# A change to a kernel

A Trainium2 kernel in raw Bass. Each change is traced through the code before it is run; then its result is given, and at the end why.

## The inputs

From the reference program:

~~~python
D_MODEL = 1024
BATCH = 1
SEQ = 128
DEPTH = 2
DEC_BATCH = 1
DEC_SEQ = 512
PAST_LEN = 128
GRID_W = 64
EPS = 1e-6
GLA_HEADS = 4
GLA_DK = 64
GLA_DV = 128
GLA_LOWRANK = 16
GLA_TAU = 16.0
GLA_CHUNK = 64
GLA_QK = GLA_HEADS * GLA_DK
GLA_V = GLA_HEADS * GLA_DV
POOL_GROUPS = 4
POOL_GROUP_DIM = 128
POOL_WINDOWS = (2, 4, 8, 16)
POOL_DIM = POOL_GROUPS * POOL_GROUP_DIM
IN0_DIM = 2 * GLA_QK + 2 * GLA_V + 2 * GLA_LOWRANK + POOL_DIM
MIX0_DIM = GLA_V + POOL_DIM
ATT_HEADS = 16
ATT_KV_HEADS = 4
ATT_HD = 64
ATT_WINDOW = 128
ATT_BLOCK = 128
ROPE_THETA = 10000.0
IN1_DIM = (ATT_HEADS + 2 * ATT_KV_HEADS) * ATT_HD
PEER_HEADS = 8
PEER_NKEYS = 128
PEER_N = PEER_NKEYS * PEER_NKEYS
PEER_QDIM = 256
PEER_HALF = PEER_QDIM // 2
PEER_TOPK = 16
PEER_TOK_BLOCK = 128
kernel_name = 'hybrid_flow_ctx_prefix_step'
~~~

The reference program's inputs, by name, type and shape:

~~~text
x_prompt: float32 [1, 128, 1024]
x_sample: float32 [1, 512, 1024]
state_l0_gla: float32 [1, 2, 4, 64, 128]
cache_l1_k: float32 [1, 128, 4, 64]
cache_l1_v: float32 [1, 128, 4, 64]
c: float32 [1, 1024]
c_ctx: float32 [1024]
l0_w_mod: float32 [1024, 6144]
l0_b_mod: float32 [6144]
l0_norm1: float32 [1024]
l0_w_in: float32 [1024, 2080]
l0_w_alpha_f: float32 [16, 256]
l0_b_alpha_f: float32 [256]
l0_w_alpha_b: float32 [16, 256]
l0_b_alpha_b: float32 [256]
l0_gla_norm: float32 [128]
l0_pool_w: float32 [4, 128, 128]
l0_pool_scale: float32 [512]
l0_w_out: float32 [1024, 1024]
l0_norm2: float32 [1024]
l0_peer_wq: float32 [1024, 2048]
l0_peer_keys: float32 [8, 2, 128, 128]
l0_peer_u: float32 [16384, 1024]
l0_peer_v: float32 [16384, 1024]
l1_w_mod: float32 [1024, 6144]
l1_b_mod: float32 [6144]
l1_norm1: float32 [1024]
l1_w_in: float32 [1024, 1536]
l1_q_norm: float32 [64]
l1_k_norm: float32 [64]
l1_sink: float32 [16]
l1_w_out: float32 [1024, 1024]
l1_norm2: float32 [1024]
l1_peer_wq: float32 [1024, 2048]
l1_peer_keys: float32 [8, 2, 128, 128]
l1_peer_u: float32 [16384, 1024]
l1_peer_v: float32 [16384, 1024]
~~~

## The kernel

This version passes the check below. Parts that the changes do not touch are left out, as marked.

~~~python
from contextlib import ExitStack
import numpy as np
import concourse.bass as bass
from concourse import mybir
F32 = mybir.dt.float32
I32 = mybir.dt.int32
U32 = mybir.dt.uint32
U8 = mybir.dt.uint8
ALU = mybir.AluOpType
ACT = mybir.ActivationFunctionType
AX = mybir.AxisListType
P = 128
D = 1024
DK = D // P
PROMPT_TILES = 1
LATENT_TILES = 4
TILES = PROMPT_TILES + LATENT_TILES
# ... lines 18 to 20 left out
QK = HEADS0 * DKH
VW = HEADS0 * DV
LOWRANK = 16
POOL_WINDOWS = (2, 4, 8, 16)
IN0 = 2 * QK + 2 * VW + 2 * LOWRANK + VW
Q0, K0, V0, R0, Z0, PIN0 = 0, QK, 2 * QK, 2 * QK + VW, 2 * QK + 2 * VW, 2 * QK + 2 * VW + 2 * LOWRANK
LEVELS = 7
QH, KVH, HD = 16, 4, 64
IN1 = (QH + 2 * KVH) * HD
GRID_W = 64
PH, NKEYS, TOPK = 8, 128, 16
# ... lines 32 to 37 stand in the diff
    sums = np.zeros((2, LEVELS + 1, P, P), np.float32)
    masks = np.zeros((2, LEVELS, P, P), np.float32)
    for lv in range(LEVELS):
        m = P >> (lv + 1)
        mid = x // (2 * m) * 2 * m + m
# ... lines 43 to 59 left out
    for v, (first, last) in enumerate(((1, 1), (1, 0), (0, 0), (0, 1))):
# ... lines 61 to 74 left out
def rope_constants():
    half = HD // 2
# ... lines 77 to 83 left out
    shape = (LATENT_TILES, P, HD)
# ... lines 85 to 93 left out
class Core:
    def __init__(self, nc, a, block, meeting):
        self.nc, self.a, self.block, self.meeting, self.meetings = nc, a, block, meeting, 0
        self.bg = None
        self.cleared = []
    def meet(self, clear=()):
# ... lines 100 to 104 left out
        def _(act):
            act.drain().then_inc(meeting, 1)
            act.wait_ge(meeting, 4 * n)
        @self.block.vector
        def _(dve):
            dve.drain().then_inc(meeting, 1)
            dve.wait_ge(meeting, 4 * n)
        @self.block.tensor
        def _(pe):
            pe.drain().then_inc(meeting, 1)
            pe.wait_ge(meeting, 4 * n)
        @self.block.sync
        def _(sp):
            sp.drain().then_inc(meeting, 1)
            sp.wait_ge(meeting, 4 * n)
            for sem in clear:
                sp.sem_clear(sem)
        for sem in self.cleared:
            nc.release_semaphore(sem)
        self.cleared = list(clear)
class Stage:
    def __init__(self, core, tag, units=0, rate=None):
        self.core, self.tag, self.stack, self.sems = core, tag, ExitStack(), []
        self.units = units
        self.rate, self.on_pe = rate if rate else (0.0, None)
    def __enter__(self):
        self.stack.__enter__()
        self.base = self.core.bg.goal if self.core.bg else 0
# ... lines 133 to 141 left out
    def tick(self, name, eng, unit):
        if self.core.bg and self.rate:
            self.core.bg.upto(name, eng, self.base + int(unit * self.rate))
    def sb(self, name, shape, dt=F32):
        return self.stack.enter_context(self.core.nc.sbuf_tensor(f"{self.tag}_{name}", shape, dt))
    def ps(self, name, shape):
        return self.stack.enter_context(self.core.nc.psum_tensor(f"{self.tag}_{name}", shape, F32))
    def sem(self, name):
        self.sems.append(self.core.nc.alloc_semaphore(f"{self.tag}_{name}"))
        return self.sems[-1]
class Order:
    def __init__(self, eng, sem):
        self.eng, self.sem, self.n = eng, sem, 0
    def __call__(self, ins):
        ins.then_inc(self.sem, 1)
        self.n += 1
        self.eng.wait_ge(self.sem, self.n)
# ... lines 159 to 162 left out
def modulation_stage(core, layer, tag, rate=None):
    nc, a = core.nc, core.a
    CH, WSLOTS = 512, 2
    CHUNKS = MODW // CH
    with Stage(core, tag, CHUNKS, rate) as s:
# ... lines 168 to 173 left out
        cond_in = s.sem("cond_in")
        b_in = [s.sem(f"b_in{i}") for i in range(2)]
        w_in = [s.sem(f"w_in{i}") for i in range(WSLOTS)]
        stored = [s.sem(f"stored{i}") for i in range(2)]
        exp_done, dve_order, silu_done = s.sem("exp_done"), s.sem("dve_order"), s.sem("silu_done")
        mm_done, add_done = s.sem("mm_done"), s.sem("add_done")
        block = core.block
        @block.sync
        def _(sp):
# ... lines 183 to 189 stand in the diff
                    sp.wait_ge(add_done, n - 1)
                    sp.dma_start(core.env["mods"][:, layer * MODW + (n - 2) * CH:layer * MODW + (n - 1) * CH],
                                 m[:, n % 2, :]).then_inc(stored[n % 2], 16)
# ... lines 193 to 199 stand in the diff
            for i in range(2):
                sp.wait_ge(stored[i], CHUNKS // 2 * 16)
        @block.scalar
        def _(act):
            act.wait_ge(cond_in, 32)
            nc.scalar.activation(gate[:], cond[:], ACT.Exp, scale=-1.0).then_inc(exp_done, 1)
            for n in range(CHUNKS):
                s.tick("scalar", act, n + 1)
        @block.vector
        def _(dve):
            order = Order(dve, dve_order)
            dve.wait_ge(exp_done, 1)
            order(nc.vector.tensor_scalar_add(gate[:], gate[:], 1.0))
            order(nc.vector.reciprocal(gate[:], gate[:]))
            nc.vector.tensor_tensor(act_c[:], cond[:], gate[:], ALU.mult).then_inc(silu_done, 1)
            for n in range(CHUNKS):
                dve.wait_ge(mm_done, n + 1)
                dve.wait_ge(b_in[n % 2], n // 2 * 16 + 16)
                nc.vector.tensor_tensor(m[:, n % 2, :], m[:, n % 2, :], ps[0:2, n % 2, :], ALU.add).then_inc(add_done, 1)
                s.tick("vector", dve, n + 1)
        @block.tensor
        def _(pe):
            pe.wait_ge(silu_done, 1)
            for n in range(CHUNKS):
                pe.wait_ge(w_in[n % WSLOTS], n // WSLOTS * 16 + 16)
                if n >= 2:
                    pe.wait_ge(add_done, n - 1)
                for k in range(DK):
                    mm = nc.tensor.matmul(ps[0:2, n % 2, :], act_c[:, k, :], w[:, n % WSLOTS, k, :],
                                          start=(k == 0), stop=(k == DK - 1))
                mm.then_inc(mm_done, 1)
                s.tick("tensor", pe, n + 1)
def load_stage(core):
    nc, a, env = core.nc, core.a, core.env
    with Stage(core, "load") as s:
        loaded = s.sem("loaded")
        block = core.block
        @block.sync
        def _(sp):
            sp.dma_start(env["x"][:, 0, :], a["x_prompt"].rearrange("o p d -> p (o d)")).then_inc(loaded, 16)
            sp.dma_start(env["x"][:, 1:TILES, :], a["x_sample"].rearrange("o (t p) d -> p (o t) d", p=P)).then_inc(loaded, 16)
            sp.dma_start(env["ident"][:], a["k_ident"]).then_inc(loaded, 16)
            sp.wait_ge(loaded, 48)
def norm_stage(core, tag, tiles, layer, norm, which, hT, rate=None):
    nc, a, env = core.nc, core.a, core.env
    x, h, ident = env["x"], env["h"], env["ident"]
    c = cond_of(tiles)
    NT = len(tiles)
    base = layer * MODW + which * 3 * D
    with Stage(core, tag, NT, rate) as s:
        gain = s.sb("gain", [P, D])
        ma = s.sb("scale", [P, D])
        mb = s.sb("shift", [P, D])
        junk = s.sb("junk", [P, D])
        ss = s.sb("ss", [P, NT])
        ps = s.ps("ps", [P, 2, D])
        mod_in, sq_done, mean_done, sqrt_done = s.sem("mod_in"), s.sem("sq_done"), s.sem("mean_done"), s.sem("sqrt_done")
        dve_order, act_order, h_done, tr_done, hT_done = (s.sem("dve_order"), s.sem("act_order"), s.sem("h_done"),
                                                          s.sem("tr_done"), s.sem("hT_done"))
        block = core.block
        @block.sync
        def _(sp):
            sp.dma_start(gain[:], broadcast_row(norm)).then_inc(mod_in, 16)
            sp.dma_start(ma[:], broadcast_row(env["mods"][c, base + D:base + 2 * D])).then_inc(mod_in, 16)
            sp.dma_start(mb[:], broadcast_row(env["mods"][c, base:base + D])).then_inc(mod_in, 16)
        @block.scalar
        def _(act):
# ... lines 267 to 274 left out
            for i in range(NT):
                act.wait_ge(tr_done, i + 1)
                nc.scalar.activation(hT[:, :, i * P:(i + 1) * P],
                                     ps[:, i % 2, :].rearrange("p (k n) -> p k n", k=DK), ACT.Copy).then_inc(hT_done, 1)
                s.tick("scalar", act, i + 1)
        @block.vector
        def _(dve):
            order = Order(dve, dve_order)
            dve.wait_ge(mod_in, 48)
            order(nc.vector.scalar_tensor_tensor(ma[:], ma[:], 1.0, gain[:], ALU.add, ALU.mult))
            dve.wait_ge(sq_done, 1)
            nc.vector.tensor_scalar(ss[:], ss[:], 1.0 / D, EPS, ALU.mult, ALU.add).then_inc(mean_done, 1)
            dve.wait_ge(sqrt_done, 1)
            order(nc.vector.reciprocal(ss[:], ss[:]))
            for i, t in enumerate(tiles):
                order(nc.vector.scalar_tensor_tensor(h[:, t, :], x[:, t, :], ss[:, i:i + 1], ma[:], ALU.mult, ALU.mult))
                nc.vector.tensor_tensor(h[:, t, :], h[:, t, :], mb[:], ALU.add).then_inc(h_done, 1)
                s.tick("vector", dve, i + 1)
        @block.tensor
        def _(pe):
            for i, t in enumerate(tiles):
                pe.wait_ge(h_done, i + 1)
                if i >= 2:
                    pe.wait_ge(hT_done, i - 1)
                for k in range(DK):
                    mm = nc.tensor.transpose(ps[:, i % 2, k * P:(k + 1) * P], h[:, t, k * P:(k + 1) * P], ident[:])
                mm.then_inc(tr_done, 1)
                s.tick("tensor", pe, i + 1)
def projection_stage(core, tag, NT, hT, w_dram, n_out, chunk, out, rate=None):
    nc = core.nc
    n_chunks = n_out // chunk
    with Stage(core, tag, n_chunks * NT, rate) as s:
        w = s.sb("w", [P, 2, DK, chunk])
        ps = s.ps("ps", [P, 4, 512])
# ... lines 309 to 321 stand in the diff
                pe.wait_ge(w_in[n % 2], n // 2 * 16 + 16)
                for t in range(NT):
                    i = n * NT + t
                    if i >= 4:
                        pe.wait_ge(out_done, i - 3)
                    for k in range(DK):
                        mm = nc.tensor.matmul(ps[:, i % 4, 0:chunk], hT[:, k, t * P:(t + 1) * P], w[:, n % 2, k, :],
                                              start=(k == 0), stop=(k == DK - 1))
                    mm.then_inc(mm_done, 1)
                    s.tick("tensor", pe, i + 1)
        @block.scalar
        def _(act):
            for n in range(n_chunks):
                for t in range(NT):
                    i = n * NT + t
                    act.wait_ge(mm_done, i + 1)
                    nc.scalar.activation(out[:, t, n * chunk:(n + 1) * chunk], ps[:, i % 4, 0:chunk],
                                         ACT.Copy).then_inc(out_done, 1)
                    s.tick("scalar", act, i + 1)
        @block.vector
        def _(dve):
            for i in range(n_chunks * NT):
                if s.rate:
                    dve.wait_ge(mm_done, i + 1)
                s.tick("vector", dve, i + 1)
def output_stage(core, tag, tiles, layer, rows, w_dram, rate=None):
    nc, env = core.nc, core.env
    x, ident = env["x"], env["ident"]
    c = cond_of(tiles)
    NT = len(tiles)
    base = layer * MODW + 2 * D
    with Stage(core, tag, 2 * NT, rate) as s:
        w = s.sb("w", [P, DK, D])
        g = s.sb("gate", [P, D])
        rT = s.sb("rT", [P, min(2, NT), DK, P])
        tmp = s.sb("tmp", [P, D])
        pt = s.ps("pt", [P, D])
        po = s.ps("po", [P, 2, D])
        w_in, g_in, tr_done, rT_done = s.sem("w_in"), s.sem("g_in"), s.sem("tr_done"), s.sem("rT_done")
        mm_done, gated, added = s.sem("mm_done"), s.sem("gated"), s.sem("added")
# ... lines 362 to 368 stand in the diff
            def turn(t):
                if t:
                    pe.wait_ge(rT_done, t)
                for k in range(DK):
                    mm = nc.tensor.transpose(pt[:, k * P:(k + 1) * P], rows[:, tiles[t], k * P:(k + 1) * P], ident[:])
                mm.then_inc(tr_done, 1)
            turn(0)
            pe.wait_ge(w_in, 16)
# ... lines 377 to 390 left out
        def _(act):
            for t in range(NT):
                act.wait_ge(tr_done, t + 1)
                if t >= 2:
                    act.wait_ge(mm_done, t - 1)
                nc.scalar.activation(rT[:, t % 2], pt[:].rearrange("p (k n) -> p k n", k=DK),
                                     ACT.Copy).then_inc(rT_done, 1)
                s.tick("scalar", act, 2 * t + 1)
                s.tick("scalar", act, 2 * t + 2)
        @block.vector
        def _(dve):
            dve.wait_ge(g_in, 16)
            for t in range(NT):
                s.tick("vector", dve, 2 * t + 1)
                dve.wait_ge(mm_done, t + 1)
                if t:
                    dve.wait_ge(added, t)
                nc.vector.tensor_tensor(tmp[:], po[:, t % 2, :], g[:], ALU.mult).then_inc(gated, 1)
                dve.wait_ge(gated, t + 1)
                xt = x[:, tiles[t], :]
                nc.vector.tensor_tensor(xt, xt, tmp[:], ALU.add).then_inc(added, 1)
                s.tick("vector", dve, 2 * t + 2)
def decay_stage(core, tag, tiles, pr, la, st, wsum_key, rate=None):
    nc, a, env = core.nc, core.a, core.env
    NT = len(tiles)
    prompt = cond_of(tiles) == 0
    with Stage(core, tag, NT, rate) as s:
# ... lines 418 to 426 left out
        wz_clear, wz_in, st_in, st_out = s.sem("wz_clear"), s.sem("wz_in"), s.sem("st_in"), s.sem("st_out")
        zt_tr, zt_done, z_mm, l_done, la_done = (s.sem(n) for n in ("zt_tr", "zt_done", "z_mm", "l_done", "la_done"))
        k_mm, kx_done, ku_done, b_mm, eb_done, c_mm, c_done = (
            s.sem(n) for n in ("k_mm", "kx_done", "ku_done", "b_mm", "eb_done", "c_mm", "c_done"))
        act_order, dve_order = s.sem("act_order"), s.sem("dve_order")
        block = core.block
        @block.sync
        def _(sp):
# ... lines 435 to 437 left out
            sp.dma_start(wz[2 * LOWRANK:, 0:QK], a["l0_b_alpha_f"].unsqueeze(0)).then_inc(wz_in, 16)
            sp.dma_start(wz[2 * LOWRANK:, QK:2 * QK], a["l0_b_alpha_b"].unsqueeze(0)).then_inc(wz_in, 16)
# ... lines 440 to 451 left out
        def _(pe):
            pe.wait_ge(wz_in, 80)
            def decays(t):
                if t:
                    pe.wait_ge(zt_done, t)
                nc.tensor.transpose(pz[0:2 * LOWRANK, 0:P], pr[:, t, Z0:Z0 + 2 * LOWRANK], env["ident"][:]).then_inc(zt_tr, 1)
# ... lines 458 to 518 left out
        def _(dve):
# ... lines 520 to 523 left out
            def decays(t):
                dve.wait_ge(l_done, t + 1)
                nc.vector.scalar_tensor_tensor(la[:, t, :], pl[:], 0.0, u[:], ALU.min, ALU.subtract).then_inc(la_done, 1)
            decays(0)
            for t in range(NT):
# ... lines 529 to 532 left out
                nc.vector.tensor_tensor(ku[:], kx[:], k_rows, ALU.mult).then_inc(ku_done, 1)
# ... lines 534 to 550 left out
def gla_stage(core, tag, tiles, pr, la, st, mix, rate=None):
    nc, a, env = core.nc, core.a, core.env
    NT = len(tiles)
    latent = cond_of(tiles) == 1
    HALVES = 2
    UN = NT * HALVES
    SL = LEVELS + 1
    BATCH = 4
    BATCHES = -(-(1 + 2 * LEVELS) // BATCH)
    SC = 1 + 2 * LEVELS
    with Stage(core, tag, UN * BATCHES, rate) as s:
# ... lines 562 to 575 left out
        pscore = s.ps("pscore", [P, 2, BATCH, P])
# ... lines 577 to 579 left out
        const_in, tr_done, qkT_done, d_mm, e_done, qe_done, ke_done = (
            s.sem(n) for n in ("const_in", "tr_done", "qkT_done", "d_mm", "e_done", "qe_done", "ke_done"))
        score_mm, score_used, o_mm, sq_done, mean_done, sqrt_done, r_exp, mix_done = (
            s.sem(n) for n in ("score_mm", "score_used", "o_mm", "sq_done", "mean_done", "sqrt_done", "r_exp", "mix_done"))
        dve_order = s.sem("dve_order")
        block = core.block
        @block.sync
        def _(sp):
            sp.dma_start(wsum[:], a["k_level_sums"]).then_inc(const_in, 16)
            sp.dma_start(wide_mask, a["k_level_masks"].rearrange("p d l n -> p (d l n)")).then_inc(const_in, 16)
            sp.dma_start(gn[:], broadcast_row(a["l0_gla_norm"])).then_inc(const_in, 16)
        @block.tensor
        def _(pe):
            pe.wait_ge(const_in, 48)
            for n in range(UN):
                t, half = divmod(n, HALVES)
# ... lines 596 to 599 left out
                        mm = nc.tensor.transpose(pt[:, j, :], pr[:, t, j * P:(j + 1) * P], env["ident"][:])
# ... lines 601 to 610 left out
                for jb in range(BATCHES):
# ... lines 612 to 622 left out
                    for j in range(jb * BATCH, min(SC, (jb + 1) * BATCH)):
                        for hh in range(2):
                            lo = 64 * hh
                            if j == 0:
                                keys, queries = qkT[lo:lo + 64, 2 + half, :], qkT[lo:lo + 64, half, :]
                            else:
                                d, lv = divmod(j - 1, LEVELS)
                                keys, queries = ke[lo:lo + 64, d, lv, :], qe[lo:lo + 64, d, lv, :]
# ... lines 631 to 646 left out
        def _(act):
            for n in range(UN):
                t, half = divmod(n, HALVES)
# ... lines 650 to 671 left out
        def _(dve):
# ... lines 673 to 675 left out
            for n in range(UN):
                t, half = divmod(n, HALVES)
# ... lines 678 to 718 left out
def pool_stage(core, tag, tiles, pr, mix, rate=None):
    nc, a = core.nc, core.a
    NT = len(tiles)
    G = len(POOL_WINDOWS)
    with Stage(core, tag, NT, rate) as s:
# ... lines 724 to 728 left out
        py = s.ps("py", [P, 2, VW])
        const_in, d_mm, d_done, y_mm, y_done = (s.sem(n) for n in ("const_in", "d_mm", "d_done", "y_mm", "y_done"))
        block = core.block
        @block.sync
        def _(sp):
            sp.dma_start(band[:], a["k_pool"]).then_inc(const_in, 16)
            sp.dma_start(pw[:], a["l0_pool_w"].rearrange("g i o -> i g o")).then_inc(const_in, 16)
            sp.dma_start(psc[:], broadcast_row(a["l0_pool_scale"])).then_inc(const_in, 16)
        @block.tensor
        def _(pe):
            pe.wait_ge(const_in, 48)
            for t in range(NT):
                first, last = t == 0, t == NT - 1
# ... lines 742 to 761 left out
        def _(act):
            for t in range(NT):
                act.wait_ge(d_mm, t + 1)
                if t >= 2:
                    act.wait_ge(y_mm, t - 1)
                nc.scalar.activation(dT[:, t % 2], pd[:, t % 2], ACT.Copy).then_inc(d_done, 1)
                s.tick("scalar", act, t + 1)
        @block.vector
        def _(dve):
            dve.wait_ge(const_in, 48)
            for t in range(NT):
                dve.wait_ge(y_mm, t + 1)
                nc.vector.tensor_tensor(mix[:, tiles[t], VW:], py[:, t % 2, :], psc[:], ALU.mult).then_inc(y_done, 1)
                s.tick("vector", dve, t + 1)
def qk_stage(core, tag, tiles, which, pr, qT, kT, vc, rate=None):
    nc, a, env = core.nc, core.a, core.env
    NT = len(which)
# ... lines 779 to 783 left out
    with Stage(core, tag, 2 * NT, rate) as s:
# ... lines 785 to 794 left out
        normed, kd_done, q_tr, k_tr, q_done, k_done, dve_order = (
            s.sem(n) for n in ("normed", "kd_done", "q_tr", "k_tr", "q_done", "k_done", "dve_order"))
        block = core.block
# ... lines 798 to 813 left out
        def _(act):
            for t, own in enumerate(which):
# ... lines 816 to 821 left out
                nc.scalar.activation(qT[:, own], pq[:], ACT.Copy, scale=HD ** -0.5).then_inc(q_done, 1)
# ... lines 823 to 830 left out
        def _(dve):
            order = Order(dve, dve_order)
            dve.wait_ge(const_in, 32 if prompt else 80 if cache else 48)
            for t, lt in enumerate(which):
# ... lines 835 to 839 left out
                nc.vector.tensor_scalar(ss[:], ss[:], 1.0 / HD, EPS, ALU.mult, ALU.add).then_inc(mean_done, 1)
# ... lines 841 to 875 left out
                        mm = nc.tensor.transpose(pq[:, j, :], pr[:, which[t], j * P:(j + 1) * P], env["ident"][:])
# ... lines 877 to 880 left out
                    mm = nc.tensor.transpose(pk[:, j, :], kd[:, j].rearrange("p u d -> p (u d)"), env["ident"][:])
# ... lines 882 to 885 left out
def attention_stage(core, tag, tiles, which, pr, qT, kT, vc, rows, rate=None):
    nc, a, env = core.nc, core.a, core.env
    NT = len(tiles)
# ... lines 889 to 900 left out
    with Stage(core, tag, UN, rate) as s:
# ... lines 902 to 908 left out
        pscore = s.ps("pscore", [P, 2, 4 * P])
        ptr = s.ps("ptr", [P, 2, 4, P])
        po = s.ps("po", [P, QH, HD])
        const_in, s_mm, max_done, neg_done, exp_done, tr_done, pT_done, o_mm, es_done, row_done, dve_order = (
            s.sem(n) for n in ("const_in", "s_mm", "max_done", "neg_done", "exp_done", "tr_done", "pT_done", "o_mm",
                               "es_done", "row_done", "dve_order"))
        block = core.block
        @block.sync
        def _(sp):
            sp.dma_start(win[:], a["k_window"]).then_inc(const_in, 16)
            sp.dma_start(sink[:], broadcast_row(a["l1_sink"])).then_inc(const_in, 16)
            sp.wait_ge(const_in, 32)
        @block.tensor
        def _(pe):
            def scores(n):
# ... lines 924 to 926 left out
                keys, _ = keys_of(t)
# ... lines 928 to 937 left out
                mm.then_inc(s_mm, 1)
            def turn(n):
                keys, _ = keys_of(which[n // QH])
                pe.wait_ge(exp_done, n + 1)
# ... lines 942 to 944 left out
                    mm = nc.tensor.transpose(ptr[:, n % 2, j, :], sc[:, n % 2, j * P:(j + 1) * P], env["ident"][:])
                mm.then_inc(tr_done, 1)
            def values(n):
                i, head = divmod(n, QH)
                g = head // (QH // KVH)
                keys, _ = keys_of(which[i])
# ... lines 951 to 966 left out
        def _(act):
            for n in range(UN):
# ... lines 969 to 973 left out
                nc.scalar.activation(sc[:, n % 2, 0:w], sc[:, n % 2, 0:w], ACT.Exp, bias=mx[:, n % 2:n % 2 + 1],
                                     accum_out=den[:, t % 2, head:head + 1]).then_inc(exp_done, 1)
# ... lines 976 to 980 left out
        def _(dve):
            order = Order(dve, dve_order)
            dve.wait_ge(const_in, 32)
            for n in range(UN + 2):
                if n < UN:
                    t, head = divmod(n, QH)
                    keys, m0 = keys_of(which[t])
                    w = len(keys) * P
                    dve.wait_ge(s_mm, n + 1)
# ... lines 990 to 997 left out
                    nc.vector.tensor_scalar(mx[:, n % 2:n % 2 + 1], mx[:, n % 2:n % 2 + 1], -1.0, None,
                                            ALU.mult).then_inc(neg_done, 1)
                if n >= 1 and n <= UN:
                    u = n - 1
                    keys, _ = keys_of(which[u // QH])
# ... lines 1003 to 1005 left out
                    nc.vector.tensor_copy(pT[:, u % 2, 0:len(keys), :], ptr[:, u % 2, 0:len(keys), :]).then_inc(pT_done, 1)
                if n >= 2 and (n - 2) % QH == QH - 1:
                    t = (n - 2) // QH
                    dve.wait_ge(o_mm, (t + 1) * QH)
                    dve.wait_ge(es_done, (t + 1) * QH)
                    order(nc.vector.tensor_tensor(den[:, t % 2], den[:, t % 2], es[:, t % 2], ALU.add))
                    order(nc.vector.reciprocal(den[:, t % 2], den[:, t % 2]))
                    nc.vector.tensor_tensor(rows[:, tiles[which[t]], :].rearrange("p (h d) -> p h d", d=HD), po[:],
# ... lines 1014 to 1020 stand in the diff
    tok = NT * P
    with Stage(core, tag, HC, rate) as s:
        w = s.sb("w", [P, SLOTS_W, DK, P])
        pq = s.ps("pq", [P, 2, 512])
# ... lines 1025 to 1037 stand in the diff
                pe.wait_ge(w_in[n % SLOTS_W], n // SLOTS_W * 16 + 16)
                if n >= 2:
                    pe.wait_ge(qT_done, n - 1)
                for k in range(DK):
                    mm = nc.tensor.matmul(pq[:, n % 2, 0:tok], w[:, n % SLOTS_W, k, :], hT[:, k, :], start=(k == 0), stop=(k == DK - 1))
                mm.then_inc(q_mm, 1)
                s.tick("tensor", pe, n + 1)
        @block.scalar
        def _(act):
            for n in range(HC):
                act.wait_ge(q_mm, n + 1)
                nc.scalar.activation(qT[:, n, :], pq[:, n % 2, 0:tok], ACT.Copy).then_inc(qT_done, 1)
                s.tick("scalar", act, n + 1)
        @block.vector
        def _(dve):
            for n in range(HC):
# ... lines 1054 to 1090 stand in the diff
        @block.scalar
        def _(act):
            for u in range(14):
                s.tick("scalar", act, u + 1)
            act.wait_ge(shifted, 1)
            nc.scalar.activation(ts[:], ts[:], ACT.Exp).then_inc(exp_done, 1)
        @block.vector
        def _(dve):
            order = Order(dve, dve_order)
            unit = [0]
            def tick():
                unit[0] += 1
                s.tick("vector", dve, unit[0])
# ... lines 1104 to 1114 left out
                        else:
                            x = nc.vector.max_index(idx[:, j, 8:16], val[:, j, 8:16], left(j))
                    order(x)
                    tick()
            dve.wait_ge(s_mm, 1)
# ... lines 1120 to 1151 stand in the diff
            order(nc.vector.reciprocal(gs[:], gs[:]))
            nc.vector.tensor_tensor(gates[:, tile, :].rearrange("p (h k) -> p h k", h=PH), ts[:],
                                    gs[:].unsqueeze(2).to_broadcast([P, PH, TOPK]), ALU.mult).then_inc(core.bg.selected, 1)
def places_on_pe(count):
    return [r for r in range(RING) if r * count // RING != (r + 1) * count // RING]
class Experts:
# ... lines 1158 to 1163 left out
        self.core, self.goal, self.limit, self.first, self.added, self.ended, self.opened = core, 0, 0, 0, 0, 0, 0
        self.done = {"vector": 0, "scalar": 0, "tensor": 0}
        self.sequence = [(layer, t) for layer in range(2) for t in range(TILES)]
        self.experts = mem.sb("experts", [P, TILES, SLOTS], I32)
        self.gates = mem.sb("gates", [P, TILES, SLOTS])
# ... lines 1169 to 1175 left out
        self.py = mem.stack.enter_context(nc.psum_tensor("sum_rows", [P, D], F32))
# ... lines 1177 to 1182 left out
        self.sum_done, self.order, self.zero_done = new("sum_done"), new("order"), new("zero_done")
# ... lines 1184 to 1189 left out
        core, nc = self.core, self.core.nc
        @core.block.gpsimd
        def _(pool):
            for q, (layer, t) in enumerate(self.sequence):
                pool.wait_ge(self.selected, q + 1)
                for n in range(SLOTS):
                    rnd, r = divmod(q * SLOTS + n, RING)
                    pool.wait_ge(self.used[r], rnd + 1)
                    nc.gpsimd.indirect_dma_start(self.ring[:, r, :], None, core.a[f"l{layer}_uv"],
                                                 bass.IndirectOffsetOnAxis(ap=self.experts[:, t, n:n + 1], axis=0)
                                                 ).then_inc(self.row_in[r], 16)
# ... lines 1201 to 1235 left out
    def take_h(self, dve, q, t):
        nc = self.core.nc
        if not isinstance(q, int) or q:
            dve.wait_ge(self.dot_done, q * SLOTS)
        nc.vector.tensor_copy(self.hc[:], self.core.env["h"][:, bass.ds(t, 1), :].rearrange("p o d -> p (o d)")).then_inc(self.hc_done, 1)
# ... lines 1241 to 1262 left out
    def end_tile(self, dve, q, t, last_add):
# ... lines 1264 to 1268 left out
        nc.vector.tensor_tensor(self.yv[:], self.yv[:], self.py[:], ALU.add).then_inc(self.order, 1)
        dve.wait_ge(self.order, 2 * q + 1)
        nc.vector.tensor_tensor(self.yv[:], self.yv[:], self.g2[:], ALU.mult).then_inc(self.order, 1)
        dve.wait_ge(self.order, 2 * q + 2)
        nc.vector.tensor_tensor(x, x, self.yv[:], ALU.add).then_inc(self.tile_done, 1)
    def prepare(self):
        nc, block = self.core.nc, self.core.block
        @block.vector
        def _(dve):
            nc.vector.memset(self.zero[:], 0.0).then_inc(self.zero_done, 1)
            for r in range(RING):
                dve.sem_inc(self.used[r], 1)
    def load_gate(self, layer, c):
        core, nc = self.core, self.core.nc
        core.meet()
        with Stage(core, f"g2_{layer}_{c}") as s:
            g_in = s.sem("g_in")
            base = layer * MODW + 5 * D
            @core.block.sync
            def _(sp):
                sp.dma_start(self.g2[:], broadcast_row(core.env["mods"][c, base:base + D])).then_inc(g_in, 16)
                sp.wait_ge(g_in, 16)
# ... lines 1291 to 1305 left out
    def step(self, name, eng, n):
        rnd, r = divmod(n, RING)
        q, at = divmod(n, SLOTS)
        layer, t = self.sequence[q]
# ... lines 1310 to 1337 left out
                def _(eng):
                    self.upto(name, eng, goal)
# ... lines 1340 to 1347 left out
        before = self.owners.count("tensor")
# ... lines 1349 to 1370 left out
    def rounds(self, name, eng, first, last, layer, before, at):
        mine = [r for r in range(RING) if r not in self.on_pe]
        with eng.Fori(first, last) as i:
            def add(r):
# ... lines 1375 to 1393 left out
        before = self.owners.count("tensor")
# ... lines 1395 to 1412 left out
def layer0_mixer(core, tag, tiles, rates):
    env, a = core.env, core.a
    NT = len(tiles)
    with Stage(core, f"{tag}_mix") as m:
        pr = m.sb("pr", [P, NT, IN0])
        with Stage(core, f"{tag}_mixh") as t:
            hT = t.sb("hT", [P, DK, NT * P])
            norm_stage(core, f"{tag}_norm", tiles, 0, a["l0_norm1"], 0, hT, rates["norm"])
            projection_stage(core, f"{tag}_in", NT, hT, a["l0_w_in"], IN0, IN0 // 5, pr, rates["in"])
        with Stage(core, f"{tag}_gla") as t:
            la = t.sb("la", [P, NT, 2 * QK])
            st = t.sb("st", [P, 2, NT, 2, DV])
            with Stage(core, f"{tag}_wk") as u:
                wk = u.sb("wk", [P, 2, P])
                decay_stage(core, f"{tag}_decay", tiles, pr, la, st, wk, rates["decay"])
            gla_stage(core, f"{tag}_gla", tiles, pr, la, st, env["h"], rates["gla"])
        pool_stage(core, f"{tag}_pool", tiles, pr, env["h"], rates["pool"])
def layer1_rows(core, tag, tiles, pr, rates):
    a = core.a
    NT = len(tiles)
    with Stage(core, f"{tag}_atth") as t:
        hT = t.sb("hT", [P, DK, NT * P])
        norm_stage(core, f"{tag}_norm", tiles, 1, a["l1_norm1"], 0, hT, rates["norm"])
# ... lines 1436 to 1473 stand in the diff
    mods = nc.dram_tensor("mods", (2, 2 * MODW), F32).ap()
    with ExitStack() as outer:
        meeting = outer.enter_context(nc.semaphore("meeting"))
        core = Core(nc, a, outer.enter_context(nc.Block()), meeting)
        mem = outer.enter_context(Stage(core, "core"))
        env = core.env = {"mods": mods}
        modulation_stage(core, 0, "mod0")
        core.env.update(x=mem.sb("x", [P, TILES, D]), h=mem.sb("h", [P, TILES, D]), ident=mem.sb("ident", [P, P]))
        load_stage(core)
        bg = Experts(core, mem)
        core.bg = bg
        bg.prepare()
        bg.gather_all()
        layer0_mixer(core, "p0", prompt, NO_ROWS)
        first_experts(core, "p0", 0, 0, NO_ROWS)
        bg.load_gate(0, 0)
        bg.allow(1)
        layer0_mixer(core, "s0", latents, MIXER_RATES)
        first_experts(core, "s0a", first, 0, MIXER_RATES)
# ... lines 1493 to 1496 left out
        with Stage(core, "p1_att") as m:
            pr = m.sb("pr", [P, PROMPT_TILES, IN1])
            layer1_rows(core, "p1", prompt, pr, PROMPT_RATES)
            qT, kT, vc = turned_queries(pr), m.sb("kT", [P, KVH, PROMPT_TILES, P]), None
# ... lines 1501 to 1503 left out
        with Stage(core, "s1_att") as m:
            pr = m.sb("pr", [P, LATENT_TILES, IN1])
            qT, kT, vc = turned_queries(pr), m.sb("kT", [P, KVH, LATENT_TILES + 1, P]), m.sb("vc", [P, KVH * HD])
            half = LATENT_TILES // 2
# ... lines 1508 to 1529 left out
def store_stage(core):
    a, env = core.a, core.env
    with Stage(core, "store") as s:
        stored = s.sem("stored")
        @core.block.sync
        def _(sp):
            sp.dma_start(a["out_prompt"].rearrange("o p d -> p (o d)"), env["x"][:, 0, :]).then_inc(stored, 16)
            sp.dma_start(a["out_sample"].rearrange("o (t p) d -> p (o t) d", p=P), env["x"][:, 1:TILES, :]).then_inc(stored, 16)
            sp.wait_ge(stored, 32)
_PLAIN = ["x_prompt", "x_sample", "state_l0_gla", "cache_l1_k", "cache_l1_v", "c", "c_ctx", "l0_w_mod", "l0_b_mod",
          "l0_norm1", "l0_w_in", "l0_w_alpha_f", "l0_b_alpha_f", "l0_w_alpha_b", "l0_b_alpha_b", "l0_gla_norm",
          "l0_pool_w", "l0_pool_scale", "l0_w_out", "l0_norm2", "l0_peer_wq", "l1_w_mod", "l1_b_mod", "l1_norm1",
# ... lines 1542 to 1549 stand in the diff
        arrays[f"l{layer}_uv"] = np.concatenate([np.asarray(inputs[f"l{layer}_peer_u"]), np.asarray(inputs[f"l{layer}_peer_v"])], 1)
    arrays["k_level_sums"], arrays["k_key_sums"], arrays["k_level_masks"] = decay_constants()
    arrays["k_pool"] = pool_constants()
    arrays["k_rope"] = rope_constants()
    win = window_constants()
# ... lines 1555 to 1561 stand in the diff
    from concourse.bass_utils import run_bass_kernel_spmd as _run
    nc = _bacc.Bacc("TRN2", target_bir_lowering=False, num_devices=1)
    given = host_arrays(inputs)
    arrays, a = {}, {}
    for name, v in given.items():
        arrays[f"in_{name}"] = v
        a[name] = nc.dram_tensor(f"in_{name}", v.shape, mybir.dt.from_np(v.dtype), kind="ExternalInput").ap()
    for name, shape in _OUTS.items():
# ... lines 1570 to 1573 left out
~~~

## The check

Each version is built for the chip and then run in the instruction-level simulator with its race detector on. The run must end, and the outputs must be finite and agree with the reference within bounds. A version can fail by a data race, a semaphore race, a deadlock, NaN or inf, wrong values, a read of memory that it has not written, or a refusal by the build. The simulator fills memory that was never written with NaN and refuses most reads of bytes that still belong to an earlier tile. The race detector takes semaphore waits and drains, with what follows from them, as order. Queue order serves between TensorE's matmuls and transposes, except in the row-tile case below; on another engine it does not order a compute instruction's write after an earlier compute instruction's read, whatever the distance. It also counts as data races, when nothing orders them, two engines on one PSUM bank and 32-partition quadrant, reads included; two matmuls from different row tiles of one tiling mode into one bank and quadrant; and two Pool instructions in which different Q7 cores both read or both write the same 16 partitions, the cores being counted from each operand's start partition. A wait on an engine's compute instruction covers its earlier compute instructions. Most reads of SBUF or PSUM bytes last written under another tensor's name are refused, padding included.

## Change 1, to the kernel above

~~~diff
--- before.py
+++ after.py
@@ -32,6 +32,8 @@
 SLOTS = PH * TOPK
 RING = 8
 MODW = 6 * D
+PAIRS = ((0, 1, 16, 0), (1, 2, 8, 16), (3, 5, 4, 32), (8, 8, 1, 52))
+CANDS = 60
 def decay_constants():
     u = np.arange(P)[:, None]
     x = np.arange(P)[None, :]
@@ -183,7 +185,7 @@
             with nc.allow_non_contiguous_dma(reason="two vectors laid onto partitions"):
                 sp.dma_start(cond[:, :, 0], a["c_ctx"].rearrange("(k p) -> p k", p=P)).then_inc(cond_in, 16)
                 sp.dma_start(cond[:, :, 1], a["c"].rearrange("o (k p) -> p (o k)", p=P)).then_inc(cond_in, 16)
-            wv = a[f"l{layer}_w_mod"].rearrange("(k p) n -> p k n", p=P)
+            wv = a[f"l{layer}_w_mod"]
             bias = a[f"l{layer}_b_mod"]
             for n in range(CHUNKS + 2):
                 if n >= 2:
@@ -193,7 +195,7 @@
                 if n < CHUNKS:
                     if n >= WSLOTS:
                         sp.wait_ge(mm_done, n - WSLOTS + 1)
-                    sp.dma_start(w[:, n % WSLOTS], wv[:, :, n * CH:(n + 1) * CH]).then_inc(w_in[n % WSLOTS], 16)
+                    sp.dma_start(w[:, n % WSLOTS].rearrange("p k n -> p (k n)"), wv[n]).then_inc(w_in[n % WSLOTS], 16)
                     if n >= 2:
                         sp.wait_ge(stored[n % 2], n // 2 * 16)
                     sp.dma_start(m[:, n % 2, :], bias[n * CH:(n + 1) * CH].partition_broadcast(2)).then_inc(b_in[n % 2], 16)
@@ -309,13 +311,12 @@
         w_in = [s.sem(f"w_in{i}") for i in range(2)]
         mm_done, out_done = s.sem("mm_done"), s.sem("out_done")
         block = core.block
-        wv = w_dram.rearrange("(k p) n -> p k n", p=P)
         @block.sync
         def _(sp):
             for n in range(n_chunks):
                 if n >= 2:
                     sp.wait_ge(mm_done, (n - 1) * NT)
-                sp.dma_start(w[:, n % 2], wv[:, :, n * chunk:(n + 1) * chunk]).then_inc(w_in[n % 2], 16)
+                sp.dma_start(w[:, n % 2].rearrange("p k n -> p (k n)"), w_dram[n]).then_inc(w_in[n % 2], 16)
         @block.tensor
         def _(pe):
             for n in range(n_chunks):
@@ -362,7 +363,7 @@
         block = core.block
         @block.sync
         def _(sp):
-            sp.dma_start(w[:], w_dram.rearrange("(k p) n -> p k n", p=P)).then_inc(w_in, 16)
+            sp.dma_start(w[:].rearrange("p k n -> p (k n)"), w_dram[0]).then_inc(w_in, 16)
             sp.dma_start(g[:], broadcast_row(env["mods"][c, base:base + D])).then_inc(g_in, 16)
         @block.tensor
         def _(pe):
@@ -1014,7 +1015,7 @@
                                             den[:, t % 2].unsqueeze(2).to_broadcast([P, QH, HD]), ALU.mult).then_inc(row_done, 1)
                 if n >= 2:
                     s.tick("vector", dve, n - 1)
-def query_stage(core, tag, NT, layer, hT, qT, rate=None):
+def query_stage(core, tag, NT, layer, hT, qT, keys, keys_in, rate=None):
     nc, a = core.nc, core.a
     HC = 2 * PH
     SLOTS_W = 4
@@ -1025,13 +1026,15 @@
         w_in = [s.sem(f"w_in{i}") for i in range(SLOTS_W)]
         q_mm, qT_done = s.sem("q_mm"), s.sem("qT_done")
         block = core.block
-        wv = a[f"l{layer}_peer_wq"].rearrange("(k p) n -> p k n", p=P)
+        wv = a[f"l{layer}_peer_wq"]
         @block.sync
         def _(sp):
             for n in range(HC):
                 if n >= SLOTS_W:
                     sp.wait_ge(q_mm, n - SLOTS_W + 1)
-                sp.dma_start(w[:, n % SLOTS_W], wv[:, :, n * P:(n + 1) * P]).then_inc(w_in[n % SLOTS_W], 16)
+                sp.dma_start(w[:, n % SLOTS_W].rearrange("p k n -> p (k n)"), wv[n]).then_inc(w_in[n % SLOTS_W], 16)
+            sp.dma_start(keys[:, 0:HC * NKEYS], a[f"l{layer}_peer_keys"].rearrange("p h n -> p (h n)")).then_inc(keys_in, 16)
+            sp.dma_start(keys[:, HC * NKEYS:], a["k_count"]).then_inc(keys_in, 16)
         @block.tensor
         def _(pe):
             for n in range(HC):
@@ -1054,37 +1057,34 @@
                 if rate:
                     dve.wait_ge(q_mm, n + 1)
                 s.tick("vector", dve, n + 1)
-def select_stage(core, tag, tile, at, layer, qT, experts, gates, rate=None):
-    nc, a = core.nc, core.a
+def select_stage(core, tag, tile, at, qT, keys, keys_in, experts, gates, rate=None):
+    nc = core.nc
     HC = 2 * PH
+    iota, starts = keys[:, HC * NKEYS:HC * NKEYS + TOPK], keys[:, HC * NKEYS + TOPK:]
     LOW = -3.0e38
     with Stage(core, tag, 21, rate) as s:
-        keys = s.sb("keys", [P, HC, NKEYS])
         rest = s.sb("rest", [P, HC, NKEYS])
         vals = s.sb("vals", [P, HC, TOPK])
         i1 = s.sb("i1", [P, HC, TOPK], U32)
         idxf = s.sb("idxf", [P, HC, TOPK])
-        iota = s.sb("iota", [P, TOPK])
-        cand = s.sb("cand", [P, PH, TOPK * TOPK])
-        cand2 = rest[:].rearrange("p (h c) n -> p h (c n)", c=2)
+        jumps = s.sb("jumps", [P, PH, TOPK])
+        cand = s.sb("cand", [P, PH, CANDS])
+        cand2 = s.sb("cand2", [P, PH, CANDS])
+        hot = rest[:].rearrange("p h n -> p (h n)").rearrange("p (h k y) -> p h k y", h=PH, k=TOPK)
         ts = s.sb("ts", [P, PH, TOPK])
         tp = s.sb("tp", [P, PH, TOPK], U32)
-        tu = s.sb("tu", [P, PH, TOPK], U32)
-        pa = s.sb("pa", [P, 2, PH, TOPK])
+        pf = s.sb("pf", [P, PH, TOPK])
+        low = s.sb("low", [P, PH, TOPK])
         ef = s.sb("ef", [P, 2, PH, TOPK])
         gs = s.sb("gs", [P, PH])
         pscore = s.ps("pscore", [P, HC, NKEYS])
-        keys_in, s_mm, dve_order, shifted, exp_done = (s.sem(n) for n in ("keys_in", "s_mm", "dve_order", "shifted", "exp_done"))
+        s_mm, dve_order, shifted, exp_done = (s.sem(n) for n in ("s_mm", "dve_order", "shifted", "exp_done"))
         block = core.block
-        @block.sync
-        def _(sp):
-            sp.dma_start(keys[:], a[f"l{layer}_peer_keys"]).then_inc(keys_in, 16)
-            sp.dma_start(iota[:], a["k_iota"]).then_inc(keys_in, 16)
         @block.tensor
         def _(pe):
             pe.wait_ge(keys_in, 32)
             for n in range(HC):
-                mm = nc.tensor.matmul(pscore[:, n, :], qT[:, n, at * P:(at + 1) * P], keys[:, n, :], start=True, stop=True)
+                mm = nc.tensor.matmul(pscore[:, n, :], qT[:, n, at * P:(at + 1) * P], keys[:, n * NKEYS:(n + 1) * NKEYS], start=True, stop=True)
             mm.then_inc(s_mm, 1)
             for u in range(21):
                 s.tick("tensor", pe, u + 1)
@@ -1120,32 +1120,45 @@
             top16(lambda j: pscore[:, j, :], HC, vals, i1, lambda j: rest[:, j, :])
             va = vals[:].rearrange("p (h c) k -> p h c k", c=2)
             ia = idxf[:].rearrange("p (h c) k -> p h c k", c=2)
-            cand4 = cand[:].rearrange("p h (x y) -> p h x y", x=TOPK)
-            cand24 = cand2.rearrange("p h (x y) -> p h x y", x=TOPK)
-            shape = [P, PH, TOPK, TOPK]
-            nc.vector.tensor_copy(idxf[:], i1[:])
-            order(nc.vector.tensor_tensor(cand4, va[:, :, 0, :].unsqueeze(3).to_broadcast(shape),
-                                          va[:, :, 1, :].unsqueeze(2).to_broadcast(shape), ALU.add))
+            order(nc.vector.tensor_copy(idxf[:], i1[:]))
+            for x0, nx, ny, at0 in PAIRS:
+                shape = [P, PH, nx, ny]
+                pairs = nc.vector.tensor_tensor(cand[:, :, at0:at0 + nx * ny].rearrange("p h (x y) -> p h x y", x=nx),
+                                                va[:, :, 0, x0:x0 + nx].unsqueeze(3).to_broadcast(shape),
+                                                va[:, :, 1, 0:ny].unsqueeze(2).to_broadcast(shape), ALU.add)
+            each_start = starts.unsqueeze(1).to_broadcast([P, PH, TOPK])
+            order(nc.vector.scalar_tensor_tensor(ia[:, :, 0, :], ia[:, :, 0, :], float(NKEYS * 64), each_start, ALU.mult, ALU.add))
+            nc.vector.tensor_copy(jumps[:, :, 0:1], ia[:, :, 0, 0:1])
+            order(nc.vector.tensor_tensor(jumps[:, :, 1:], ia[:, :, 0, 1:], ia[:, :, 0, 0:TOPK - 1], ALU.subtract))
             tick()
             top16(lambda j: cand[:, j, :], PH, ts, tp, lambda j: cand2[:, j, :])
-            nc.vector.tensor_single_scalar(tu[:], tp[:], 4, ALU.logical_shift_right)
-            order(nc.vector.tensor_single_scalar(tp[:], tp[:], 15, ALU.bitwise_and))
-            nc.vector.tensor_copy(pa[:, 0], tu[:])
-            order(nc.vector.tensor_copy(pa[:, 1], tp[:]))
-            dve.wait_ge(keys_in, 32)
             order(nc.vector.tensor_copy(gs[:], ts[:, :, 0]))
+            nc.vector.tensor_copy(pf[:], tp[:])
             nc.vector.tensor_tensor(ts[:], ts[:], gs[:].unsqueeze(2).to_broadcast([P, PH, TOPK]), ALU.subtract).then_inc(shifted, 1)
-            for half in range(2):
-                order(nc.vector.tensor_tensor(cand[:].rearrange("p h (k y) -> p (h k) y", k=TOPK),
-                                              iota[:].unsqueeze(1).to_broadcast([P, SLOTS, TOPK]),
-                                              pa[:, half].rearrange("p h k -> p (h k)").unsqueeze(2).to_broadcast([P, SLOTS, TOPK]),
-                                              ALU.is_equal))
-                tick()
-                order(nc.vector.tensor_tensor(cand24, cand4, ia[:, :, half, :].unsqueeze(2).to_broadcast(shape), ALU.mult))
-                tick()
-                order(nc.vector.tensor_reduce(ef[:, half], cand24, AX.X, ALU.add))
-                tick()
-            order(nc.vector.scalar_tensor_tensor(experts[:, tile, :], ef[:, 0].rearrange("p h k -> p (h k)"), float(NKEYS),
+            dve.wait_ge(shifted, 1)
+            wide = [P, SLOTS, TOPK]
+            flat = hot.rearrange("p h k y -> p (h k) y")
+            shape = [P, PH, TOPK, TOPK]
+            order(nc.vector.tensor_tensor(flat, pf[:].rearrange("p h k -> p (h k)").unsqueeze(2).to_broadcast(wide),
+                                          starts.unsqueeze(1).to_broadcast(wide), ALU.is_ge))
+            tick()
+            order(nc.vector.tensor_tensor(hot, hot, jumps[:].unsqueeze(2).to_broadcast(shape), ALU.mult))
+            tick()
+            order(nc.vector.tensor_reduce(ef[:, 0], hot, AX.X, ALU.add))
+            tick()
+            order(nc.vector.tensor_copy(tp[:], ef[:, 0]))
+            order(nc.vector.tensor_single_scalar(tp[:], tp[:], 63, ALU.bitwise_and))
+            order(nc.vector.tensor_copy(low[:], tp[:]))
+            nc.vector.tensor_tensor(pf[:], pf[:], low[:], ALU.subtract)
+            order(nc.vector.tensor_tensor(ef[:, 0], ef[:, 0], low[:], ALU.subtract))
+            order(nc.vector.tensor_tensor(flat, iota.unsqueeze(1).to_broadcast(wide),
+                                          pf[:].rearrange("p h k -> p (h k)").unsqueeze(2).to_broadcast(wide), ALU.is_equal))
+            tick()
+            order(nc.vector.tensor_tensor(hot, hot, ia[:, :, 1, :].unsqueeze(2).to_broadcast(shape), ALU.mult))
+            tick()
+            order(nc.vector.tensor_reduce(ef[:, 1], hot, AX.X, ALU.add))
+            tick()
+            order(nc.vector.scalar_tensor_tensor(experts[:, tile, :], ef[:, 0].rearrange("p h k -> p (h k)"), 1.0 / 64,
                                                  ef[:, 1].rearrange("p h k -> p (h k)"), ALU.mult, ALU.add))
             dve.wait_ge(exp_done, 1)
             order(nc.vector.tensor_reduce(gs[:], ts[:], AX.X, ALU.add))
@@ -1436,38 +1449,38 @@
         projection_stage(core, f"{tag}_in", NT, hT, a["l1_w_in"], IN1, IN1 // 4, pr, rates["in"])
 def turned_queries(pr):
     return pr[:, :, 0:QH * HD].rearrange("p t (j n) -> p t j n", j=QH // 2)
-def queries(core, tag, tiles, layer, qT, rates):
+def queries(core, tag, tiles, layer, qT, keys, keys_in, rates):
     a = core.a
     NT = len(tiles)
     with Stage(core, f"{tag}_h") as t:
         hT = t.sb("hT", [P, DK, NT * P])
         norm_stage(core, f"{tag}_pnorm", tiles, layer, a[f"l{layer}_norm2"], 1, hT, rates["norm"])
-        query_stage(core, f"{tag}_query", NT, layer, hT, qT, rates["query"])
+        query_stage(core, f"{tag}_query", NT, layer, hT, qT, keys, keys_in, rates["query"])
 def first_experts(core, tag, tile, layer, rates):
     bg = core.bg
     output_stage(core, f"{tag}_out", [tile], layer, core.env["h"], core.a[f"l{layer}_w_out"], rates["out"])
     with Stage(core, f"{tag}q") as q:
-        qT = q.sb("qT", [P, 2 * PH, P])
-        queries(core, tag, [tile], layer, qT, rates)
-        select_stage(core, f"{tag}_select", tile, 0, layer, qT, bg.experts, bg.gates, rates["select"])
+        qT, keys, keys_in = q.sb("qT", [P, 2 * PH, P]), q.sb("keys", [P, 2 * PH * NKEYS + 2 * TOPK]), q.sem("keys_in")
+        queries(core, tag, [tile], layer, qT, keys, keys_in, rates)
+        select_stage(core, f"{tag}_select", tile, 0, qT, keys, keys_in, bg.experts, bg.gates, rates["select"])
 def other_experts(core, tag, tiles, layer, q0, rates):
     bg = core.bg
     bg.allow(q0 + 1)
     output_stage(core, f"{tag}_out", tiles, layer, core.env["h"], core.a[f"l{layer}_w_out"], rates["out"])
     with Stage(core, f"{tag}q") as q:
-        qT = q.sb("qT", [P, 2 * PH, len(tiles) * P])
-        queries(core, tag, tiles, layer, qT, rates)
+        qT, keys, keys_in = q.sb("qT", [P, 2 * PH, len(tiles) * P]), q.sb("keys", [P, 2 * PH * NKEYS + 2 * TOPK]), q.sem("keys_in")
+        queries(core, tag, tiles, layer, qT, keys, keys_in, rates)
         for i, t in enumerate(tiles):
-            select_stage(core, f"{tag}_select{t}", t, i, layer, qT, bg.experts, bg.gates, rates["select" if i else "first select"])
+            select_stage(core, f"{tag}_select{t}", t, i, qT, keys, keys_in, bg.experts, bg.gates, rates["select" if i else "first select"])
             bg.allow(q0 + 2 + i)
 NO_ROWS = dict.fromkeys(("norm", "in", "decay", "gla", "pool", "out", "query", "select", "qk", "attend"))
 PE_0, PE_2, PE_4, PE_6, PE_8 = (places_on_pe(n) for n in (0, 2, 4, 6, 8))
 PROMPT_RATES = {"norm": (7.0, PE_4), "in": (3.0, PE_2), "qk": (7.5, PE_4), "attend": (2.0, PE_2), "out": (6.0, PE_2),
-                "query": (1.3, PE_0), "select": (1.7, PE_8)}
+                "query": (1.3, PE_0), "select": (2.2, PE_8)}
 MIXER_RATES = {"norm": (2.0, PE_4), "in": (1.6, PE_0), "decay": (4.0, PE_4), "gla": (1.6, PE_8), "pool": (2.0, PE_2),
-               "out": (2.0, PE_0), "query": (0.8, PE_0), "select": (1.5, PE_8)}
+               "out": (2.0, PE_0), "query": (0.8, PE_0), "select": (2.0, PE_8)}
 LATENT_RATES = {"norm": (6.0, PE_4), "in": (3.0, PE_0), "qk": (5.5, PE_4), "attend": (1.6, PE_2), "out": (5.5, PE_0),
-                "query": (3.0, PE_0), "first select": (1.4, PE_8), "select": (1.8, PE_8)}
+                "query": (3.0, PE_0), "first select": (2.0, PE_8), "select": (2.2, PE_8)}
 def program(nc, a):
     prompt, latents = list(range(PROMPT_TILES)), list(range(PROMPT_TILES, TILES))
     first, others = latents[0], latents[1:]
@@ -1542,8 +1555,14 @@
           "l1_w_in", "l1_q_norm", "l1_k_norm", "l1_sink", "l1_w_out", "l1_norm2", "l1_peer_wq"]
 _OUTS = {"out_prompt": (1, P, D), "out_sample": (1, LATENT_TILES * P, D), "out_state": (1, 2, HEADS0, DKH, DV),
          "out_k": (1, P, KVH, HD), "out_v": (1, P, KVH, HD)}
+_STREAMED = {"l0_w_mod": 512, "l1_w_mod": 512, "l0_w_in": IN0 // 5, "l1_w_in": IN1 // 4, "l0_w_out": D, "l1_w_out": D,
+             "l0_peer_wq": P, "l1_peer_wq": P}
+def by_chunks(w, chunk):
+    w = np.asarray(w)
+    return np.ascontiguousarray(w.reshape(DK, P, w.shape[1] // chunk, chunk).transpose(2, 1, 0, 3)
+                                .reshape(w.shape[1] // chunk, P, DK * chunk))
 def host_arrays(inputs):
-    arrays = {n: np.ascontiguousarray(inputs[n]) for n in _PLAIN}
+    arrays = {n: by_chunks(inputs[n], _STREAMED[n]) if n in _STREAMED else np.ascontiguousarray(inputs[n]) for n in _PLAIN}
     for layer in range(2):
         keys = np.asarray(inputs[f"l{layer}_peer_keys"])
         arrays[f"l{layer}_peer_keys"] = np.ascontiguousarray(keys.transpose(3, 0, 1, 2).reshape(P, 2 * PH, NKEYS))
@@ -1555,7 +1574,8 @@
     none = np.zeros((P, 1, P), np.float32)
     arrays["k_window"] = np.ascontiguousarray(np.concatenate([win, none, win[:, 0:2], none], 1))
     arrays["k_ident"] = np.eye(P, dtype=np.float32)
-    arrays["k_iota"] = np.tile(np.arange(TOPK, dtype=np.float32), (P, 1))
+    starts = [at + i * ny for _, nx, ny, at in PAIRS for i in range(nx)]
+    arrays["k_count"] = np.tile(np.concatenate([np.arange(TOPK), starts]).astype(np.float32), (P, 1))
     return arrays
 def kernel(**inputs):
     import concourse.bacc as _bacc
~~~

### Trace

1. The hunks in order.
 - Constants: `PAIRS`, `CANDS = 60`.
 - Modulation, projection and output stages: weight DMAs read pre-chunked DRAM (`wv[n]`, `w_dram[n]`, `w_dram[0]`) into flattened `w` slots.
 - `query_stage`: the same weight change, plus two DMAs into `keys` on `keys_in`.
 - `select_stage`: `keys`, `iota` and `starts` come from outside; new `jumps`, `cand`/`cand2` (60 wide), `hot` (a view of `rest`), `pf`, `low`; `tu` and `pa` go, as do the sync block and the DVE wait on `keys_in`.
 - Selection tail: new decoding of pair positions.
 - `queries`, `first_experts`, `other_experts`: `keys` and `keys_in` belong to stage `q`.
 - Rates: the select rates rise.
 - Host: `by_chunks`, `_STREAMED`, `k_count` in place of `k_iota`.

2. Weight layout. `by_chunks` reshapes to (k, p, n, c), transposes by (2,1,0,3) to (n, p, k, c), then flattens to (n, p, k·c). The destination `w[:, slot].rearrange("p k n -> p (k n)")` has the same k-major order, so `w[p,k,c]` receives row k·128+p, column n·chunk+c, as before. For `l0_w_in`, 2080/5 = 416, with n running 0 to 4. For `l1_w_in`, 1536/4 = 384, with n 0 to 3. For mod, 6144/512 = 12, with n 0 to 11. For `peer_wq`, 16 chunks of 128. For `w_out`, one chunk of 1024 and row length 8192, equal to DK·D. Shapes agree, and the increments and slot waits (`mm_done`, `q_mm`) are unchanged.

3. Can `keys` be read before it lands? It is [P, 2080]: columns 0:2048 come from `peer_keys`, 2048: from `k_count`, which is 16 + 16 = 32 columns. Two increments of 16 make 32, and PE has `pe.wait_ge(keys_in, 32)` before its first matmul. DVE lost its own wait. Its first use of `starts` comes after `dve.wait_ge(s_mm, 1)`; `s_mm` is raised by the last matmul, issued after PE's wait for 32. The order DMA, PE, `s_mm`, DVE therefore holds transitively, which the detector accepts. In later selects of one `q`, `keys_in` stays at 32 and `s_mm` is a fresh semaphore of each stage, so the same chain serves.

4. Could the DMAs outlive something? `query_stage` ends without a wait on them. Their target and semaphore belong to `q`, which encloses the selects, and PE waits for the full 32 inside the first select. Any clear of `keys_in` at the end of `q` follows a meeting in which PE takes part after that wait. `Stage.__exit__` is left out, but `meet` shows the drains on every engine printed and the clear only after `sp.wait_ge(meeting, 4 * n)`. `keys` is allocated when `q` opens, after `output_stage` has closed, and nobody else writes it.

5. Candidate coverage. The blocks fill 0..15 (x=0, y<16), 16..31 (x=1,2, y<8), 32..51 (x=3..7, y<4) and 52..59 (x=8..15, y=0): 16+16+20+8 = 60, so no column stays unwritten. A top-16 sum of sorted lists needs (x+1)(y+1) ≤ 16: x=1 allows 8, x=2 allows 5, x=3 allows 4, x=7 allows 2, x=8 allows 1. All are inside, so the set of winners is unchanged.

6. DVE order around the candidates. `order(tensor_copy(idxf, i1))` is complete before `ia` is altered. The four pair adds carry no increment, but the following `order(scalar_tensor_tensor(ia...))` waits on a later DVE instruction, and such a wait covers earlier ones. The adds write disjoint columns and read `vals`, which `top16` closed with `order(x)`. The in-place update of `ia[:, :, 0, :]` uses one pattern for input and output. The copy to `jumps[:, :, 0:1]` is covered by the wait on the next instruction, which writes columns 1:16 only. `top16` over `cand` begins after that. Its helper lines are partly left out; they receive 60-wide rows instead of 256, and 60 exceeds the 8 that one max takes.

7. Decoding values. `starts` is 0,16,24,32,36,40,44,48,52..59, 16 entries. After the update, A[x] = 8192·i0[x] + starts[x], at most 127·8192+59 = 1040443, below 2^24, so the fp32 arithmetic is exact. `jumps` holds A[0], then differences. For position 0, only start 0 qualifies and the sum is A[0]. For position 26, starts 0,16,24 qualify and the sum is A[2]. For 59, all qualify and it is A[15]. Negative differences do no harm, since any partial sum of these integers stays below 2^24.
 `& 63` returns starts[x], because 8192·i0 has zeros there and 59 < 64. Position 26 gives `pf` = 2, which is y. `ef[:,0] - low` is 8192·i0; times 1/64 it is 128·i0, the old `NKEYS` factor. `ef[:,1]` selects i1[y] by equality with `iota`, 0..15. `ia[:, :, 1, :]` was not altered. The index is exact in the I32 output.

8. Hazards in the tail. `gs` is ordered before the subtract reads it. `pf` is copied from `tp` without an increment, but `dve.wait_ge(shifted, 1)` waits on the later subtract and covers it. `hot` overwrites `rest`, whose last use was in the first `top16`, already waited on; `cand2` now has its own storage. The rewrite of `tp` follows the `pf` copy's completion. The copy to `tp`, the mask and the copy to `low` are each ordered. `pf - low` is unmarked, yet the next `order` covers it before `is_equal` reads `pf`. Scalar changes `ts` after `shifted`; DVE next touches `ts` after `exp_done`. No gap remains.

9. Operand legality. The largest operands are [P,8,16,16], the rank that the old code had. `hot` is 8·16·16 = 2048 elements, exactly `rest`. The bitwise operation acts on U32 input and output; float inputs are converted by `tensor_copy` first. All operands start at partition 0 in SBUF, so the cross-quadrant case that the Trainium skill's VectorE page warns of does not arise.

10. Ticks and rates. DVE still ticks once after pair formation and six times in the tail, likely keeping 21. `shifted` likely stays behind the same unit as Scalar's 14 ticks, so both would ask for the same rows there. Could higher rates ask for rows that are not selected? The mixer before select already asked, after `allow(1)`, for 8+32+16+51+8+4+2+12 = 133 of 128 rows in a passing version, so `upto` or the goal must be bounded by `limit`. The cap's lines are left out, but 2.0·21 = 42 more only meets a bound already exercised.

11. Space. Select shrinks: `keys` leaves, `cand` goes from 8192 to 1920 bytes. `queries` gains 8320 bytes. With three tiles: qT 24576 + keys 8320 + hT 12288 + w 16384 = 61568 bytes above the residents. The layer 0 mixer holds pr 33280 + hT 16384 + w 26624 = 76288 above the same residents and fits. Layer 1's nesting is left out, so its total cannot be formed. PSUM is unchanged.

12. Nothing found fails. The riskiest new access is DVE's read of `starts` without its own DMA wait, closed by `dve.wait_ge(s_mm, 1)` behind `pe.wait_ge(keys_in, 32)`. The residual risk is in the hidden nesting and the `upto` lines. The forecast is a pass.

Verdict before the run: it passes the check (chance of passing: 88 in 100).

### Result

The version passed the check. It also gave the right result on a Trainium2 chip.

## Why change 1 passed

A near version was refused by the build:

~~~text
AssertionError: ran out of SBUF while allocating tensor s0_gla_sg (dt.float32[128, 512]); need 2048B, have 1968B (base=227376, top=229344)
  line 1505, in program: layer0_mixer(core, "s0", latents, MIXER_RATES)
  line 1441, in layer0_mixer: gla_stage(core, f"{tag}_gla", tiles, pr, la, st, env["h"], rates["gla"])
  line 576, in gla_stage: sg = s.sb("sg", [P, VW])
  line 148, in sb: return self.stack.enter_context(self.core.nc.sbuf_tensor(f"{self.tag}_{name}", shape, dt))
~~~

From that version to this one (the hunks that bear on the fault; 7 others are left out):

~~~diff
--- before.py
+++ after.py
@@ -1060,6 +1059,7 @@
                 s.tick("vector", dve, n + 1)
 def select_stage(core, tag, tile, at, qT, keys, keys_in, experts, gates, rate=None):
-    nc, env = core.nc, core.env
+    nc = core.nc
     HC = 2 * PH
+    iota, starts = keys[:, HC * NKEYS:HC * NKEYS + TOPK], keys[:, HC * NKEYS + TOPK:]
     LOW = -3.0e38
     with Stage(core, tag, 21, rate) as s:
@@ -1461,5 +1461,5 @@
     output_stage(core, f"{tag}_out", [tile], layer, core.env["h"], core.a[f"l{layer}_w_out"], rates["out"])
     with Stage(core, f"{tag}q") as q:
-        qT, keys, keys_in = q.sb("qT", [P, 2 * PH, P]), q.sb("keys", [P, 2 * PH, NKEYS]), q.sem("keys_in")
+        qT, keys, keys_in = q.sb("qT", [P, 2 * PH, P]), q.sb("keys", [P, 2 * PH * NKEYS + 2 * TOPK]), q.sem("keys_in")
         queries(core, tag, [tile], layer, qT, keys, keys_in, rates)
         select_stage(core, f"{tag}_select", tile, 0, qT, keys, keys_in, bg.experts, bg.gates, rates["select"])
@@ -1469,5 +1469,5 @@
     output_stage(core, f"{tag}_out", tiles, layer, core.env["h"], core.a[f"l{layer}_w_out"], rates["out"])
     with Stage(core, f"{tag}q") as q:
-        qT, keys, keys_in = q.sb("qT", [P, 2 * PH, len(tiles) * P]), q.sb("keys", [P, 2 * PH, NKEYS]), q.sem("keys_in")
+        qT, keys, keys_in = q.sb("qT", [P, 2 * PH, len(tiles) * P]), q.sb("keys", [P, 2 * PH * NKEYS + 2 * TOPK]), q.sem("keys_in")
         queries(core, tag, tiles, layer, qT, keys, keys_in, rates)
         for i, t in enumerate(tiles):
@@ -1492,6 +1492,5 @@
         env = core.env = {"mods": mods}
         modulation_stage(core, 0, "mod0")
-        core.env.update(x=mem.sb("x", [P, TILES, D]), h=mem.sb("h", [P, TILES, D]), ident=mem.sb("ident", [P, P]),
-                        iota=mem.sb("iota", [P, TOPK]), starts=mem.sb("starts", [P, TOPK]))
+        core.env.update(x=mem.sb("x", [P, TILES, D]), h=mem.sb("h", [P, TILES, D]), ident=mem.sb("ident", [P, P]))
         load_stage(core)
         bg = Experts(core, mem)
~~~

The tightest place the runs show is SBUF in the latent layer-0 mixer. The near version kept `iota=mem.sb("iota", [P, TOPK])` and `starts=mem.sb("starts", [P, TOPK])` in `core`'s memory, alive through every later stage. Each takes 16 × 4 = 64 bytes per partition, 128 together. Its build stopped at `s0_gla_sg`: "need 2048B, have 1968B", 80 bytes short. Without the two tensors, and with no other change there, 1968 + 128 = 2096 bytes remain: it fits.

The passing version leaves `core.env.update` as it was and puts both tables into the tail of `q.sb("keys", [P, 2 * PH * NKEYS + 2 * TOPK])`. That tensor exists only inside the `q` stage, which opens after the mixer has closed. The GLA stage therefore meets the same residents as in the passing kernel. The rule comes from the message: live allocations must fit below 229344.

The move needs a load order. The second DMA raises `keys_in` to 32, `pe.wait_ge(keys_in, 32)` precedes the matmuls, and Vector reads `starts` after `dve.wait_ge(s_mm, 1)`. No run shown here lacks that order.

The trace in hindsight. Step 3 decided the data side: DMA to PE to `s_mm` to Vector; steps 5 and 7 recount correctly (60 candidates, 1040443 at most). No step that the verdict rests on is false, step 10's tick counts apart. Step 11 compared the query stage's sum, 61568, with part of the mixer's and missed the tight place: `sg` in the GLA stage. The reason it holds is that nothing resident was added. Step 12 accordingly named the `starts` read as riskiest.
Steps 4, 6, 10 and 11 lean on left-out lines: `Stage.__exit__`, `top16`, `upto`, layer 1's nesting. Step 10 contradicts itself: with a Vector total of 21 and six ticks in the tail, 15 ticks precede `shifted`, against Scalar's 14, so "keeping 21" and "the same unit" cannot both be true. Neither is true: `top16` ticks five times a call, so 5 + 1 + 5 = 11 ticks precede `shifted`, and Vector's total is 17. The six tail ticks are as many as before the change. The pass settles the rates and layer 1's space for this build and run.

To carry over. When a change adds small constant tables, check which stage's lifetime holds them: long-lived ones count against the fullest stage anywhere in the kernel, while ones placed in a short stage need a load-to-read order shown there.
